# A change to a kernel

A Trainium2 kernel in Tile. Each change is traced through the code before it is run; then its result is given, and at the end why.

## The reference

~~~python
import numpy as np
def setup_inputs():
    batch, m, k, n = 16, 512, 1024, 768
    return {
        "x": np.random.randn(batch, m, k).astype(np.float32),
        "weight": np.random.randn(k, n).astype(np.float32),
        "bias": np.random.randn(n).astype(np.float32),
        "residual": np.random.randn(batch, m, n).astype(np.float32),
    }
def reference(x: np.ndarray, weight: np.ndarray, bias: np.ndarray,
              residual: np.ndarray) -> np.ndarray:
    return (np.matmul(x, weight) + bias + residual).astype(np.float32)
import numpy as _np_drawn
_drawn = setup_inputs
def setup_inputs():
    _np_drawn.random.seed(127224572)
    return _drawn()
~~~

## The kernel

This version passes the check below.

~~~python
from contextlib import ExitStack
import concourse.bass as bass
import concourse.tile as tile
from concourse import mybir
from concourse._compat import with_exitstack
FP32 = mybir.dt.float32
BF16 = mybir.dt.bfloat16
U32 = mybir.dt.uint32
P = 128
Q = 32
G = 8
B = 4
ORDER = ("x0a w0 w1 bias x0b r0 x1a x1b r1 x2a x2b r2 x3a x3b r3 x4a x4b st0 st1 r4 x5a x5b r5 "
         "st2 x6a x6b r6 x7a x7b r7 st3 st4+ st6 st7a st7b st7c ").split()
PARTS = {"": (0, 8), "a": (0, 4), "b": (4, 8)}
LAST_PARTS = {"a": (0, 4), "b": (4, 6), "c": (6, 8)}
@with_exitstack
def kernel_body(
    ctx: ExitStack,
    tc: tile.TileContext,
    x: bass.AP,
    weight: bass.AP,
    bias: bass.AP,
    residual: bass.AP,
    out: bass.AP,
):
    nc = tc.nc
    with tc.tile_critical(name="all", no_gpsimd_drain=True), ExitStack() as es:
        emit(nc, es, x, weight, bias, residual, out)
def emit(nc, es, x, weight, bias, residual, out):
    x2d = x.flatten_outer_dims()
    res2d = residual.flatten_outer_dims()
    out2d = out.flatten_outer_dims()
    M, K = x2d.shape
    N = weight.shape[1]
    R = K // P
    KH = K // 2
    n_sub = M // P
    n_grp = n_sub // G
    n_bat = n_sub // B
    chunks = [(0, 512), (512, N - 512)]
    sp, act, dve, pool, pe = nc.sync, nc.scalar, nc.vector, nc.gpsimd, nc.tensor
    def sbuf(name, shape, dtype):
        return es.enter_context(nc.sbuf_tensor(name, shape, dtype))
    R_SLOT, X_SLOT = G * N, G * K
    X1, X0 = 4 * R_SLOT, 4 * R_SLOT + X_SLOT
    data = sbuf("data", [P, X0 + X_SLOT], FP32)
    w_sb = sbuf("w_sb", [P, R, N], BF16)
    bias_rows = sbuf("bias_rows", [P, N], FP32)
    bias_bc = sbuf("bias_bc", [P, N], FP32)
    xb = sbuf("xb", [P, 2, B, R // 2, 2 * Q, 2], BF16)
    tq = sbuf("tq", [P, B, R // 2, 2, Q], U32)
    xt = sbuf("xt", [P, 2, B, R // 2, P], U32)
    po = es.enter_context(nc.psum_tensor("po", [P, 4, 1024], FP32))
    sems = {}
    def sem(name):
        if name not in sems:
            sems[name] = es.enter_context(nc.semaphore(name))
        return sems[name]
    def wait(eng, name, value):
        eng.wait_ge(sem(name), value)
    class Rising:
        def __init__(self, eng, name, first, step):
            self.eng, self.name, self.step = eng, name, step
            self.reg = eng.alloc_register(f"r_{name}")
            eng.reg_mov(self.reg, first)
        def wait(self):
            self.eng.wait_ge(sem(self.name), self.reg)
            self.eng.reg_add(self.reg, self.reg, self.step)
    EV0, TM0 = 2, 1
    def group(ap, g):
        return ap[g * G * P:(g + 1) * G * P, :].rearrange("(p j) k -> p j k", p=P)
    def span(start, size):
        return data[:, start:start + size] if isinstance(start, int) else data[:, bass.ds(start, size)]
    def x_half(g, half):
        return span(X0 - (g % 2) * X_SLOT + half * (B * K), B * K).rearrange("p (t k) -> p t k", k=K)
    def r_home(g):
        return (g % 4) * R_SLOT + ((g + 1) // n_grp) * (X0 - 3 * R_SLOT)
    def r_rows(start, j, n):
        return span(start + j * N, n * N).rearrange("p (j n) -> p j n", n=N)
    w_stage = span(3 * R_SLOT, R * N).rearrange("p (r n) -> p r n", n=N)
    w_rows = weight.rearrange("(p r) n -> p r n", p=P)
    def xb_words(c):
        return xb[:, c].rearrange("p t j a r -> p (t j a r)").bitcast(U32).rearrange(
            "p (t j q a) -> p t j q a", t=B, j=R // 2, q=2)
    def cast_x(g, half, c):
        part = x_half(g, half)[:, :, c * KH:(c + 1) * KH]
        act.copy(out=xb[:, c],
                 in_=part.rearrange("p t (a j r) -> p t j a r", j=R // 2, r=2)).then_inc(sem("cast"), 1)
    def move_blocks(half, q):
        for m in range(P // Q):
            act.copy(out=xt[q * Q:(q + 1) * Q, half, :, :, m * Q:(m + 1) * Q],
                     in_=tq[m * Q:(m + 1) * Q, :, :, q]).then_inc(sem("mv"), 1)
    xa, xo = Rising(act, "xa", 16, 16), Rising(act, "xb", 16, 16)
    tm, tqs = Rising(act, "tm", 1, 1), Rising(act, "tq", 1, 1)
    with act.Fori(0, n_grp) as g:
        for half, loaded in ((0, xa), (1, xo)):
            loaded.wait()
            cast_x(g, half, 0)
            tm.wait()
            cast_x(g, half, 1)
            tqs.wait()
            for q in (0, 1):
                move_blocks(half, q)
    def transpose_blocks():
        dve.transpose(out=tq[:], in_=xb_words(0)).then_inc(sem("tq"), 1)
    def transpose_and_move(half):
        for q in (2, 3):
            words = xb_words(1)[:, :, :, q % 2]
            for m in range(P // Q):
                ins = dve.transpose(out=xt[q * Q:(q + 1) * Q, half, :, :, m * Q:(m + 1) * Q],
                                    in_=words[m * Q:(m + 1) * Q])
        ins.then_inc(sem("tm"), 1)
    def evacuate(home, j, n):
        rt = r_rows(home, j, n)
        dve.tensor_add(out=rt, in0=po[:, j % 4:j % 4 + n, :N], in1=rt).then_inc(sem("ev"), 1)
    dve.memset(bias_rows[:], 0.0).then_inc(sem("ev"), EV0)
    dve.sem_inc(sem("tm"), TM0)
    wait(dve, "bias", 16)
    dve.stream_shuffle(out=bias_bc[:], in_=bias_rows[:], mask=[0] * 32).then_inc(sem("bb"), 1)
    cast, pt, res = Rising(dve, "cast", 1, 1), Rising(dve, "pt", 2, 2), Rising(dve, "r", 16, 16)
    with dve.Fori(0, n_grp) as g:
        for half in (0, 1):
            cast.wait()
            transpose_blocks()
            cast.wait()
            transpose_and_move(half)
            if half == 0:
                with dve.If(g > 0):
                    home = r_home(g - 1)
                    for j in (4, 6):
                        pt.wait()
                        evacuate(home, j, 2)
            else:
                res.wait()
                home = r_home(g)
                for j in (0, 2):
                    pt.wait()
                    evacuate(home, j, 2)
    last = r_home(n_grp - 1)
    wait(dve, "pt", n_sub - 2)
    evacuate(last, 4, 2)
    wait(dve, "add", 29)
    for j in (6, 7):
        wait(dve, "pt", n_sub - G + 1 + j)
        evacuate(last, j, 1)
    ev_end = EV0 + n_sub // 2 + 1
    for h in (0, 1):
        part = slice(h * (R // 2), (h + 1) * (R // 2))
        wait(pool, f"w{h}", 16)
        pool.tensor_copy(out=w_sb[:, part, :], in_=w_stage[:, part, :]).then_inc(sem("wc"), 1)
    wait(pool, "bb", 1)
    def add_bias(t):
        rt = r_rows(r_home(t // G), t % G, 2)
        pool.tensor_add(out=rt, in0=rt,
                        in1=bias_bc[:, None, :].to_broadcast((P, 2, N))).then_inc(sem("add"), 1)
    adds = 0
    added = {}
    for t in range(0, n_sub - 2, 2):
        wait(pool, "ev", EV0 + t // 2 + 1)
        add_bias(t)
        adds += 1
        added[t + 1] = adds
        if t == n_sub - G - 2:
            wait(pool, "r", 16 * n_grp)
            add_bias(n_sub - 2)
            adds += 1
            assert adds == 29
    landed, stored = {}, 0
    def load_into(name):
        before = landed.get(name, 0)
        landed[name] = before + 16
        if before:
            wait(sp, name, before)
        return name
    for name in ORDER:
        into = name
        if name == "bias":
            wait(sp, "ev", EV0)
            src, dst = bias[None, :].to_broadcast((P // Q, N)), bias_rows[0:P:Q, :]
        elif name[0] == "w":
            k0 = int(name[1]) * (R // 2)
            src, dst = w_rows[:, k0:k0 + R // 2, :], w_stage[:, k0:k0 + R // 2, :]
        elif name[0] == "x":
            g, part = int(name[1]), name[2:]
            j0, j1 = PARTS[part]
            if g > 1 and part == "a":
                wait(sp, "cast", 2 * (2 * g - 2))
            if g == 3 and part == "a":
                wait(sp, "wc", 2)
            into = load_into(name[0] + part)
            src, dst = group(x2d, g)[:, j0:j1, :], x_half(g, j0 // B)
        elif name[0] == "r":
            g = int(name[1])
            if g == n_grp - 1:
                wait(sp, "cast", 2 * (2 * g))
            elif g > 3:
                wait(sp, f"st{g - 4}", 16)
            into = load_into("r")
            src, dst = group(res2d, g), r_rows(r_home(g), 0, G)
        else:
            g, part = int(name[2]), name[3:]
            n = 2 if part == "+" else 1
            j0, j1 = (LAST_PARTS if g == n_grp - 1 else PARTS)[part.strip("+")]
            end = (g + n - 1) * G + j1
            if end == n_sub:
                wait(sp, "ev", ev_end)
            else:
                wait(sp, "add", added[end - 1])
            src, dst = r_rows(r_home(g), j0, j1 - j0), group(out2d, g)[:, j0:j1, :]
            if n > 1:
                src = span(r_home(g), n * R_SLOT).rearrange("p (g k) -> p g k", g=n)
                dst = out2d[g * G * P:(g + n) * G * P, :].rearrange(
                    "(g p j) n -> p g (j n)", g=n, p=P)
            if g > 2:
                into, stored = "st", stored + 16
        sp.dma_start(out=dst, in_=src).then_inc(sem(into), 16)
    wait(sp, "st", stored)
    wait(pe, "wc", 2)
    mv, tm, ev = Rising(pe, "mv", 8, 8), Rising(pe, "tm", TM0 + 1, 1), Rising(pe, "ev", 1, 1)
    with pe.Fori(0, n_bat) as b:
        mv.wait()
        tm.wait()
        for i in range(B):
            if i % 2 == 0:
                ev.wait()
            words = xt[:, bass.ds(b % 2, 1), i].rearrange("p o j m -> p (o j) m").bitcast(
                BF16).rearrange("p j (m r) -> p j r m", r=2)
            for k in range(R):
                lhsT = words[:, k // 2, k % 2, :]
                for c, (n0, nl) in enumerate(chunks):
                    dst, rhs = po[:, i, n0:n0 + nl], w_sb[:, k, n0:n0 + nl]
                    if c == 0:
                        ins = pe.matmul(dst, lhsT=lhsT, rhs=rhs, start=(k == 0), stop=(k == R - 1))
                    else:
                        ins = pe.add_instruction(mybir.InstMatmult(
                            name=nc.get_next_instruction_name(),
                            ins=[pe.lower_ap(rhs), pe.lower_ap(lhsT, for_matmul_weights=True)],
                            outs=[pe.lower_ap(dst)],
                            start_tensor_calc=(k == 0),
                            stop_tensor_calc=(k == R - 1),
                            tile_size=(P, P), tile_position=(0, 0), ldweights=False))
            ins.then_inc(sem("pt"), 1)
_INS = ['x', 'weight', 'bias', 'residual']
_OUTS = [((16, 512, 768), 'float32')]
def kernel(**inputs):
    import numpy as _np
    import concourse.bacc as _bacc
    import concourse.tile as _tile
    from concourse import mybir as _mybir
    from concourse.bass_utils import run_bass_kernel_spmd as _run
    nc = _bacc.Bacc("TRN2", target_bir_lowering=False, num_devices=1)
    arrays, args = {}, []
    for name in _INS:
        a = _np.ascontiguousarray(inputs[name])
        if a.dtype.kind in "iu":
            a = a.astype(_np.int64)
        arrays[f"in_{name}_dram"] = a
        args.append(nc.dram_tensor(f"in_{name}_dram", a.shape, _mybir.dt.from_np(a.dtype), kind="ExternalInput").ap())
    for i, (shape, dtype) in enumerate(_OUTS):
        dt = _mybir.dt.from_np(_np.dtype(dtype))
        args.append(nc.dram_tensor(f"out_{i}_dram", shape, dt, kind="ExternalOutput").ap())
    with _tile.TileContext(nc) as tc:
        kernel_body(tc, *args)
    r = _run(nc, [arrays], core_ids=[0])
    got = tuple(r.results[0][f"out_{i}_dram"] for i in range(len(_OUTS)))
    return got[0]
~~~

## The check

Each version is built for the chip and then run in the instruction-level simulator with its race detector on. The run must end, and the outputs must be finite and agree with the reference within bounds. A version can fail by a data race, a semaphore race, a deadlock, NaN or inf, wrong values, a read of memory that it has not written, or a refusal by the build. The simulator fills memory that was never written with NaN and refuses most reads of bytes that still belong to an earlier tile. Tile gives a tile its slot at its first write; tiles of one tag take their slots in the order in which the code first writes them, while other ready work may be reordered; a deadlock over slots is found when the kernel is built. The race detector takes semaphore waits and drains, with what follows from them, as order. Queue order serves between TensorE's matmuls and transposes, except in the row-tile case below; on another engine it does not order a compute instruction's write after an earlier compute instruction's read, whatever the distance. It also counts as data races, when nothing orders them, two engines on one PSUM bank and 32-partition quadrant, reads included; two matmuls from different row tiles of one tiling mode into one bank and quadrant; and two Pool instructions in which different Q7 cores both read or both write the same 16 partitions, the cores being counted from each operand's start partition. A wait on an engine's compute instruction covers its earlier compute instructions. Most reads of SBUF or PSUM bytes last written under another tensor's name are refused, padding included.

## Change 1, to the kernel above

~~~diff
--- before.py
+++ after.py
@@ -10,9 +10,10 @@
 Q = 32
 G = 8
 B = 4
-ORDER = ("x0a w0 w1 bias x0b r0 x1a x1b r1 x2a x2b r2 x3a x3b r3 x4a x4b st0 st1 r4 x5a x5b r5 "
-         "st2 x6a x6b r6 x7a x7b r7 st3 st4+ st6 st7a st7b st7c ").split()
+ORDER = ("x0a bias w0 w1 x0b r0 x1a x1b r1 x2 r2 x3 r3 x4 st0 "
+         "st1 r4 x5 r5 x6 st2 x7 r6 st3 r7 st4+ st6 st7a st7b st7c").split()
 PARTS = {"": (0, 8), "a": (0, 4), "b": (4, 8)}
+WHOLE = 2
 LAST_PARTS = {"a": (0, 4), "b": (4, 6), "c": (6, 8)}
 @with_exitstack
 def kernel_body(
@@ -72,8 +73,8 @@
         return ap[g * G * P:(g + 1) * G * P, :].rearrange("(p j) k -> p j k", p=P)
     def span(start, size):
         return data[:, start:start + size] if isinstance(start, int) else data[:, bass.ds(start, size)]
-    def x_half(g, half):
-        return span(X0 - (g % 2) * X_SLOT + half * (B * K), B * K).rearrange("p (t k) -> p t k", k=K)
+    def x_rows(g, j, n):
+        return span(X0 - (g % 2) * X_SLOT + j * K, n * K).rearrange("p (t k) -> p t k", k=K)
     def r_home(g):
         return (g % 4) * R_SLOT + ((g + 1) // n_grp) * (X0 - 3 * R_SLOT)
     def r_rows(start, j, n):
@@ -84,13 +85,14 @@
         return xb[:, c].rearrange("p t j a r -> p (t j a r)").bitcast(U32).rearrange(
             "p (t j q a) -> p t j q a", t=B, j=R // 2, q=2)
     def cast_x(g, half, c):
-        part = x_half(g, half)[:, :, c * KH:(c + 1) * KH]
+        part = x_rows(g, half * B, B)[:, :, c * KH:(c + 1) * KH]
         act.copy(out=xb[:, c],
                  in_=part.rearrange("p t (a j r) -> p t j a r", j=R // 2, r=2)).then_inc(sem("cast"), 1)
     def move_blocks(half, q):
         for m in range(P // Q):
             act.copy(out=xt[q * Q:(q + 1) * Q, half, :, :, m * Q:(m + 1) * Q],
                      in_=tq[m * Q:(m + 1) * Q, :, :, q]).then_inc(sem("mv"), 1)
+    act.copy(out=bias_bc[:, 0:1], in_=nc.const_aps.tensor(0.0, [P, 1], FP32))
     xa, xo = Rising(act, "xa", 16, 16), Rising(act, "xb", 16, 16)
     tm, tqs = Rising(act, "tm", 1, 1), Rising(act, "tq", 1, 1)
     with act.Fori(0, n_grp) as g:
@@ -184,12 +186,13 @@
         elif name[0] == "x":
             g, part = int(name[1]), name[2:]
             j0, j1 = PARTS[part]
-            if g > 1 and part == "a":
+            if g > 1:
                 wait(sp, "cast", 2 * (2 * g - 2))
-            if g == 3 and part == "a":
+            if g == 3:
                 wait(sp, "wc", 2)
-            into = load_into(name[0] + part)
-            src, dst = group(x2d, g)[:, j0:j1, :], x_half(g, j0 // B)
+                sp.sem_inc(sem("xb"), 16 * (n_grp - WHOLE))
+            into = load_into("xb" if part == "b" else "xa")
+            src, dst = group(x2d, g)[:, j0:j1, :], x_rows(g, j0, j1 - j0)
         elif name[0] == "r":
             g = int(name[1])
             if g == n_grp - 1:
~~~

### Trace

1. The hunks, in order.
- `ORDER`: the order of `sp`'s DMAs. `bias` moves ahead of `w0 w1`; `x2` to `x7` become whole loads; `st2`, `st3`, `x7`, `r6` and `r7` change places. `WHOLE = 2` is added.
- `x_half` becomes `x_rows(g, j, n)`: the view of the two x slots in `data`.
- `cast_x`: reads through `x_rows(g, half * B, B)`.
- A new `act.copy` writes `bias_bc[:, 0:1]` from a constant zero `[P, 1]`, ahead of ACT's loop, with no increment.
- The x branch on `sp`: both waits apply to every x load of the group, a `sem_inc` of `xb` by `16 * (n_grp - WHOLE)` is added at g == 3, and the target semaphore is `xb` for part b, else `xa`.

2. Shapes and slots. M = 8192, n_sub = 64, n_grp = 8, K = 1024, N = 768. R_SLOT = 6144 and X_SLOT = 8192 elements, X1 = 24576, X0 = 32768. For halves 0 and 1, `j*K` with j = 0 or 4 gives 0 or 4096, which is the old `half * (B * K)`. A whole load has j0 = 0, n = 8, so 8192 elements, exactly one slot. x2 occupies 32768 to 40959 and x3 24576 to 32767. No allocation grows, and the addressing closes.

3. Are `xa` and `xb` counted right? `xa` receives x0a, x1a, x2, ..., x7, reaching 16, 32, 48, ..., 128. ACT's `xa` waits for 16*(g+1), so trip 2 waits for 48 and trip 7 for 128. `load_into` waits for the earlier total before each issue (x3 after 48), so two DMAs are never filling one count. `xb` receives x0b and x1b, 32 in all. Trip 2 wants 48, which only `sp.sem_inc(sem("xb"), 16 * (n_grp - WHOLE))` = +96 can give, making 128, exactly trip 7's need. The counts agree.

4. Can the increment come too late? It stands at x3, after `wait(sp, "cast", 2 * (2 * g - 2))` = 8. ACT makes four casts a trip, so 8 means trips 0 and 1, which need only `xb` 16 and 32. `wc` = 2 needs w0 and w1, already issued. Trip 2 then finds 128 for its second half. No cycle there.

5. Can the increment mix with x1b's still arriving +16? Cast 8 follows ACT's wait for `xb` 32, so x1b has landed before `sp` increments. Each wait on `xb` has one set of increments that can meet it. From trip 2 on, the second half's data is covered by the `xa` wait earlier in the same trip, since the whole load counts there.

6. Reuse of x slots. x2 over x0: cast >= 4, all four casts of trip 0. x3 over x1: cast >= 8. x7 over x5: 24, the casts of trips 0 to 5. Each covers both halves of the slot. r7's home is 3*6144 + (32768 - 18432) = 32768, the X0 slot last holding x6; `wait(sp, "cast", 2 * (2 * g))` = 28 covers trip 6. These orders hold.

7. `w_stage` is elements 18432 to 24575, the home of r3. The guard `wait(sp, "wc", 2)` sits at x3, which precedes r3 on `sp`, so r3 overwrites only weights that Pool has copied.

8. Does the new ORDER block `sp` on something behind it? `bias` waits for `ev` 2 from DVE's first memset, which depends on nothing. r4, r5, r6 wait for st0, st1, st2, all issued earlier.
- x7 needs cast 24. The last cast of trip 5 needs the `tm` of trip 5 half 0; DVE has by then passed the `r` wait of trip 4, and r4 and r5 stand ahead.
- st2 before x7 needs group 2's adds, evacuated by trip 3.
- st3 before r7 needs `added[31]` = 16, so group 3's evacuation in trip 4 half 0. Group 4's x suffices for that.
- r7 needs cast 28, from x6 and earlier transposes. Pool's wait for `r` 128 comes only after t = 54.
- st4+ needs `added[47]`, evacuated in trip 6 half 0, with x6 already loaded.
- st6 needs group 6's final rows, evacuated in trip 7 half 0, and x7 stands ahead.
No cycle is visible.

9. The new ACT instruction: `act.copy(out=bias_bc[:, 0:1], in_=nc.const_aps.tensor(0.0, [P, 1], FP32))`. FP32 in SBUF on ScalarE is a legal output. Who initialises the constant is left out of the printed lines, so nothing is claimed about that. The output does matter: `bias_bc` is already written elsewhere.

10. Is this write ordered with DVE's? DVE runs `dve.stream_shuffle(out=bias_bc[:], in_=bias_rows[:], mask=[0] * 32)`, which writes every column, column 0 included, on all 128 partitions. Going backward from the shuffle: its own wait is `wait(dve, "bias", 16)`; the bias DMA on `sp` waits for `ev` 2; `ev` 2 comes from DVE's memset. Ahead of bias on `sp` is only x0a, with no wait. No ACT increment is in that chain.
In the other direction, ACT's copy precedes every ACT wait, so nothing from DVE orders it after the shuffle.

11. Could a later ACT increment cover it? The first is `cast`, and a wait on it covers ACT's earlier copy. DVE's first wait on `cast` is in its loop, after the shuffle. Pool's read of `bias_bc` follows `bb`, which orders it after the shuffle alone; its later `ev` waits do carry ACT's copy to the adds, but they cannot order the two writers. The whole body is one `tile_critical`, with semaphores placed by hand, and none serves this pair. The Trainium skill's overview says that engines run independently and synchronise only through semaphores, and that unsynchronised access to the same memory is a hazard.

12. Does likely timing save it? The copy runs at the start while the shuffle awaits a DMA of about 2 µs, so the shuffle probably writes last and column 0 would end with the right bias. That is time, not order; between compute instructions of two engines the detector counts only waits and drains with what follows from them. The values would therefore probably be right, yet 128 words of column 0 have two unordered writers.

13. Weighing. The reordered loads, the `xb` top-up and the slot guards all close. The fault is the write-write pair on `bias_bc[:, 0:1]`, ACT's copy against DVE's `stream_shuffle`, unordered on every schedule and reached early, before the first output. The forecast is a data race report there.

Verdict before the run: it fails with a data race (chance of passing: 4 in 100).

### Result

The version failed with a data race.

~~~text
RaceCondition: Single-core race (core 0)
WRITE(bias_bc) without proper synchronization with prior op WRITE(bias_bc) which is Activation instruction #1, but this WRITE is only synchronized with Activation instructions through #0.
Prior Instruction I-57 : ACT TensorCopy out=[dt.float32@bias_bc_set:[[768, 128], [1, 1]]] in=[dt.float32@const-float32-0.0_set:[[1, 128], [1, 1]]] 
Current Instruction I-104 : DVE StreamShuffle wait:S[bias]>=16 out=[dt.float32@bias_bc_set:[[768, 128], [1, 768]]] in=[dt.float32@bias_rows_set:[[768, 128], [1, 768]]] mask=(0, 0, 0, 0, 0, 0, 0, 0, 0, 0, 0, 0, 0, 0, 0, 0, 0, 0, 0, 0, 0, 0, 0, 0, 0, 0, 0, 0, 0, 0, 0, 0)  update:S[bb]++1
~~~

## Trying a fix

Step 10 found this pair: I-57, ACT's copy, is Activation instruction #1, while I-104, DVE's StreamShuffle, is synchronized with Activation only through #0. The copy's value has no printed reader, so a target of its own suffices, without adding a wait.

~~~diff
--- before.py
+++ after.py
@@ -93,5 +93,6 @@
             act.copy(out=xt[q * Q:(q + 1) * Q, half, :, :, m * Q:(m + 1) * Q],
                      in_=tq[m * Q:(m + 1) * Q, :, :, q]).then_inc(sem("mv"), 1)
-    act.copy(out=bias_bc[:, 0:1], in_=nc.const_aps.tensor(0.0, [P, 1], FP32))
+    warm = sbuf("warm", [P, 1], FP32)
+    act.copy(out=warm[:], in_=nc.const_aps.tensor(0.0, [P, 1], FP32))
     xa, xo = Rising(act, "xa", 16, 16), Rising(act, "xb", 16, 16)
     tm, tqs = Rising(act, "tm", 1, 1), Rising(act, "tq", 1, 1)
~~~

Only ACT touches `warm`, once, so `bias_bc` keeps the shuffle as its one writer. The printed SBUF tensors total 210944 bytes per partition, against about 212992 usable; four more bytes, even padded, should fit beside the constants. A fault hidden by the early stop is the other risk: the `xb` top-up follows cast 8, hence ACT's wait for 32, and the reordered loads show no cycle. A pass is likely. Chance of passing: 90 in 100.

The patched version passed the check.

The run confirms the separate target in the simulator; the patched version was not run on a chip. The patch cures the fault, adds no order and gives up no part of the change, only four bytes per partition before padding. "The copy's value has no printed reader" holds only if the shuffle lands last: Pool's `in1=bias_bc[:, None, :]` includes column 0. No other printed place shows the same slip.

## Why change 1 failed

The check's rule decides: waits and drains, with what follows from them, count as order. Before the change DVE's shuffle was the only writer of `bias_bc`, so no order between writers was needed; the change made ACT's copy a second writer and gave the two no order.

The Trainium skill's overview calls unsynchronised concurrent access a hazard. On a chip (not run) the shuffle likely comes last, since it waits for a DMA issued behind `x0a`, but that is timing only, so harm is unclear.

The trace in hindsight. The verdict was right. Steps 10 and 11 decided it, and they hold: the backward chain from the shuffle has no ACT increment, and DVE's first wait on `cast` comes too late.

Step 12's likely timing is a guess that no chip run shows. Step 9 left the constant's initialisation open because those lines are not printed; the patched version reads the same constant and passes, which settles it for the simulator. That version also keeps the reordered loads and the `xb` top-up of 96, so the conclusions of steps 3 to 8 are borne out together in the simulator, though no run tested a hunk alone. The trace named no second fault, and none showed.

To carry over. When an instruction whose result nobody needs is added on another engine, check that its output bytes have no other reader or writer, or that waits or drains order each such access against it. Being issued at the start of its queue does not order it before another engine's later write.
